# A change to a kernel

A Trainium2 kernel in Tile. Each change is traced through the code before it is run; then its result is given, and at the end why.

## The inputs

From the reference program:

~~~python
D_MODEL = 1024
BATCH = 1
SEQ = 256
DEPTH = 2
CHUNK = 64
Q_BLOCK = 128
NORM_EPS = 1e-6
POOL_WIDTH = D_MODEL // 4
POOL_GROUPS = 4
POOL_GROUP_DIM = POOL_WIDTH // POOL_GROUPS
POOL_WINDOWS = (2, 4, 8, 16)
CONV_WIDTH = D_MODEL // 4
CONV_K = 3
SGU_WIDTH = D_MODEL // 4
SGU_GROUPS = 4
SGU_GROUP_DIM = SGU_WIDTH // SGU_GROUPS
SGU_SEG = 128
DIFF_HEADS = 4
DIFF_QK_DIM = 64
DIFF_V_DIM = 2 * DIFF_QK_DIM
ATTN_WIDTH = DIFF_HEADS * DIFF_V_DIM
REL_BUCKETS = 32
REL_MAX_DIST = 128
N_SOFTMAX_MAPS = 2 * DIFF_HEADS
N_BRANCH = 4
D_FF = 2816
N_EXPERTS = 8
TOP_K = 2
D_FF_EXPERT = 3584
N_DENSE = (DEPTH + 1) // 2
N_MOE = DEPTH // 2
OFF_POOL = 0
OFF_CONV = OFF_POOL + POOL_WIDTH
OFF_SGU = OFF_CONV + 3 * CONV_WIDTH
OFF_ATTN = OFF_SGU + 2 * SGU_WIDTH
OFF_GATE = OFF_ATTN + 3 * ATTN_WIDTH
IN_COLS = OFF_GATE + N_BRANCH * D_MODEL
kernel_name = "hybrid_pool_conv_sgu_diffattn_moe"
~~~

The reference program's inputs, by name, type and shape:

~~~text
x: float32 [1, 256, 1024]
rel_bias: float32 [32, 8]
norm1_g: float32 [2, 1024]
w_in: float32 [2, 1024, 7168]
pool_w: float32 [2, 4, 64, 64]
pool_scale: float32 [2, 256]
conv_w: float32 [2, 3, 256]
sgu_ln_g: float32 [2, 256]
sgu_w: float32 [2, 4, 128, 128]
sgu_b: float32 [2, 4, 128]
q_norm_g: float32 [2, 64]
k_norm_g: float32 [2, 64]
diff_lambda: float32 [2, 4, 64]
subln_g: float32 [2, 128]
w_branch_pool: float32 [2, 256, 1024]
w_branch_conv: float32 [2, 256, 1024]
w_branch_sgu: float32 [2, 256, 1024]
w_branch_attn: float32 [2, 512, 1024]
w_out: float32 [2, 1024, 1024]
norm2_g: float32 [2, 1024]
ffn_w_gate_up: float32 [1, 1024, 5632]
ffn_w_down: float32 [1, 2816, 1024]
router_w: float32 [1, 1024, 8]
moe_w_gate_up: float32 [1, 8, 1024, 7168]
moe_w_down: float32 [1, 8, 3584, 1024]
~~~

## The kernel

This version passes the check below. Parts that the changes do not touch are left out, as marked.

~~~python
import math
from contextlib import ExitStack
import numpy as np
import concourse.bass as bass
import concourse.tile as tile
from concourse import mybir
from concourse._compat import with_exitstack
F32 = mybir.dt.float32
F32R = mybir.dt.float32r
I32 = mybir.dt.int32
U32 = mybir.dt.uint32
AF = mybir.ActivationFunctionType
OP = mybir.AluOpType
AX = mybir.AxisListType
S = 256
D = 1024
KT = 8
HEADS = 4
OFF_POOL, OFF_CONV, OFF_SGU, OFF_ATTN, OFF_GATE = 0, 256, 1024, 1536, 3072
IN_COLS = 7168
D_FF = 2816
FE = 3584
NE = 8
EPS = 1e-6
NEG = -1e30
RAW_BUFS = 8
AHEAD = 4
HL_BUFS = 6
@with_exitstack
def trunk(ctx: ExitStack, tc: tile.TileContext, x, rel_bias, norm1_g, w_in, pool_w, pool_scale,
# ... lines 31 to 35 left out
    mm = nc.tensor.matmul
    V = nc.vector
    A = nc.scalar
    const = ctx.enter_context(tc.tile_pool(name="const", bufs=1))
    rawp = ctx.enter_context(tc.tile_pool(name="raw", bufs=RAW_BUFS))
    hlp = ctx.enter_context(tc.tile_pool(name="hl", bufs=HL_BUFS))
    psm = ctx.enter_context(tc.tile_pool(name="psm", bufs=4, space=bass.MemoryType.PSUM))
    dram = ctx.enter_context(tc.tile_pool(name="scratch", bufs=1, space=bass.MemoryType.DRAM))
    ctx.enter_context(tc.manual_schedule())
    def cols(w, c0):
        return (w[:, c0:c0 + 256].rearrange("(k p) c -> p k c", p=128), (8, 256))
    def rows(w, r0):
        return (w[r0:r0 + 256, :].rearrange("(k p) c -> p k c", p=128), (2, 1024))
    def wide(w, half, c0):
        return (w[half * 512:half * 512 + 512, c0:c0 + 512].rearrange("(k p) c -> p k c", p=128), (4, 512))
    blocks = []
    for l in range(2):
        def gates(b):
            return [cols(w_in[l], OFF_GATE + b * D + 256 * i) for i in range(4)]
        def projection(w):
            return [rows(w[l], 256 * i) for i in range(w.shape[1] // 256)]
# ... lines 57 to 71 left out
    GE = FE // 512
    NG = NE * GE
    def expert_blocks():
        for i in range(NG + 1):
            if i < NG:
                e, j = divmod(i, GE)
                for c0 in (512 * j, FE + 512 * j):
                    blocks.extend([wide(moe_w_gate_up[0, e], 0, c0), wide(moe_w_gate_up[0, e], 1, c0)])
            if i:
                e, j = divmod(i - 1, GE)
                blocks.extend([rows(moe_w_down[0, e], 512 * j), rows(moe_w_down[0, e], 512 * j + 256)])
# ... lines 83 to 86 left out
    def prep(u):
# ... lines 88 to 90 left out
        if half == 0:
            raw[i] = rawp.tile([128, a, c], F32, tag="raw", name="raw")
# ... lines 93 to 99 left out
        h = hlp.tile([128, a // 2, c], F32R, tag="h", name="wh")
        lo = hlp.tile([128, a // 2, c], F32R, tag="l", name="wl")
# ... lines 102 to 104 left out
    def nxt():
        u = pos["use"]
        pos["use"] += 1
        while pos["prep"] <= min(u + AHEAD, 2 * len(blocks) - 1):
            prep(pos["prep"])
            pos["prep"] += 1
        return ready.pop(u)
    def mm3(o, lh, ll, rh, rl, start, stop):
        mm(o, lh, rh, start=start, stop=False, skip_group_check=True)
        mm(o, lh, rl, start=False, stop=False, skip_group_check=True)
        mm(o, ll, rh, start=False, stop=stop, skip_group_check=True)
    loaded = {"set": None}
    TANH_SETS = ("exp_and_others", "gelu_and_others", "silu_and_others")
    def act_set(*names):
        if loaded["set"] not in names:
            A.preload_act_table_set(names[0])
            loaded["set"] = names[0]
    LN_EXP = "natural_log_exp_and_others"
    psa = {}
    def bank(tag="mm"):
        return (psm if tag == "mm" else psa["p"]).tile([128, 512], F32, tag=tag, name=tag)
    vrow = const.tile([128, 128], F32, name="vrow")
    nc.gpsimd.memset(vrow, 0.0)
    A.dma_start(vrow[0:16], norm1_g.rearrange("l (k p) -> (l k) p", p=128))
    def vector_rows():
        A.dma_start(vrow[16:32], norm2_g.rearrange("l (k p) -> (l k) p", p=128))
        A.dma_start(vrow[32:36], pool_scale.rearrange("l (k p) -> (l k) p", p=128))
        A.dma_start(vrow[36:48], conv_w.rearrange("l j (k p) -> (l j k) p", p=128))
        A.dma_start(vrow[48:50], subln_g)
        for h in range(2):
            A.dma_start(vrow[50:52, h * 64:h * 64 + 64], q_norm_g)
            A.dma_start(vrow[52:54, h * 64:h * 64 + 64], k_norm_g)
    jp = const.tile([128, 128], F32, name="jp")
    nc.gpsimd.iota(jp, pattern=[[1, 128]], base=0, channel_multiplier=-1,
                   allow_small_or_imprecise_dtypes=True)
    ident = const.tile([128, 128], F32, name="ident")
    V.tensor_scalar(ident, jp, 0.0, None, op0=OP.is_equal)
    ones = const.tile([128, 128], F32, name="ones")
    V.memset(ones, 1.0)
    epsc = const.tile([128, 1], F32, name="epsc")
    V.memset(epsc, EPS)
    hT = const.tile([128, KT, S], F32, name="hT")
    cv = const.tile([128, 128], F32, name="cv")
    g2c = cv[:, 24:32]
    dense = ExitStack()
    dw = dense.enter_context(tc.tile_pool(name="dense", bufs=1))
    psa["p"] = dense.enter_context(tc.tile_pool(name="psa", bufs=4, space=bass.MemoryType.PSUM))
    xt = dw.tile([128, 2, D], F32, tag="merged", name="xt")
    x2 = x[0].rearrange("(i p) d -> p i d", p=128)
    for i in range(2):
        nc.sync.dma_start(xt[:, i], x2[:, i])
    for i in range(2):
        for half in range(2):
            ps = bank()
            for j in range(4):
                nc.tensor.transpose(ps[:, j * 128:j * 128 + 128],
                                    xt[:, i, (half * 4 + j) * 128:(half * 4 + j + 1) * 128], ident)
            V.tensor_copy(hT[:, half * 4:half * 4 + 4, i * 128:i * 128 + 128],
                          ps.rearrange("p (k t) -> p k t", k=4))
    ps = bank()
# ... lines 165 to 167 left out
    pair = const.tile([128, 2], F32, name="pair")
# ... lines 169 to 171 left out
    count = const.tile([128, 2, 16], F32, name="count")
    nc.gpsimd.dma_start(count, c_count)
    xh = const.tile([128, KT, S], F32R, tag="xh", name="xh")
    xl = const.tile([128, KT, S], F32R, tag="xl", name="xl")
    rb = dw.tile([128, S], F32, name="rb")
    def bc2(t):
        return t[:, None, :].to_broadcast([128, 2, S])
    def v2(ps):
        return ps.rearrange("p (n t) -> p n t", n=2)
    def newton(r, r0, v, t):
        V.scalar_tensor_tensor(t, v, -0.5, r0, op0=OP.mult, op1=OP.mult)
        V.tensor_mul(t, t, r0)
        V.scalar_tensor_tensor(r, t, 1.5, r0, op0=OP.add, op1=OP.mult)
    def rs_begin(name, ss, n, r2=None):
        shape = list(ss.shape)
        v = dw.tile(shape, F32, tag=f"rs_{name}_v", name=f"rs_{name}_v")
        y = dw.tile(shape, F32, tag=f"rs_{name}_y", name=f"rs_{name}_y")
        t = dw.tile(shape, F32, tag=f"rs_{name}_t", name=f"rs_{name}_t")
        r = dw.tile(shape, F32, tag=f"rs_{name}_r", name=f"rs_{name}_r")
        if r2 is None:
            V.tensor_scalar(v, ss, 1.0 / n, EPS, op0=OP.mult, op1=OP.add)
        else:
            V.tensor_mul(v, ss, r2)
            V.tensor_scalar(v, v, 1.0 / n, EPS, op0=OP.mult, op1=OP.add)
        act_set(LN_EXP)
        A.activation(y, v, AF.Ln)
        A.activation(y, y, AF.Exp, scale=-0.5)
        return r, y, v, t
    def rs_end(rs):
        newton(*rs)
        return rs[0]
    def work(i, pad=0):
        return dw.tile([128, 2, S + pad], F32, tag=f"w{i}", name=f"w{i}")
    sqs = {}
    def norm_in(b, g):
        for k in (2 * b, 2 * b + 1):
            A.activation(xh[:, k], hT[:, k], AF.Copy, scale=g[:, k:k + 1])
            V.scalar_tensor_tensor(xl[:, k], hT[:, k], g[:, k:k + 1], xh[:, k].bitcast(F32),
                                   op0=OP.mult, op1=OP.subtract)
    def norm_sq():
        for b in range(4):
            sqs[b] = work(b)
            A.activation(sqs[b], hT[:, 2 * b:2 * b + 2], AF.Square)
            if b % 2:
                V.tensor_add(sqs[b], sqs[b], sqs[b - 1])
        V.tensor_add(sqs[3], sqs[3], sqs[1])
    nr = {}
    def norm_a():
        ps = bank()
        for i in range(2):
            for n in range(2):
                mm(ps[:, i:i + 1], sqs[3][:, n, i * 128:i * 128 + 128], ones[:, 0:1], start=(n == 0), stop=(n == 1))
        nr["rs"] = rs_begin("n", ps[:, 0:2], D)
        nr["tok"] = rs_end(nr["rs"])
    def norm_b():
        ps = bank()
        for i in range(2):
            nc.tensor.transpose(ps[:, i * 128:i * 128 + 128], nr["tok"][:, i:i + 1].to_broadcast([128, 128]), ident)
        V.tensor_copy(rb, ps[:, 0:S])
    def cm_block(ps):
        for half in range(2):
            h, lo = nxt()
            for kk in range(4):
                k = half * 4 + kk
                for n in range(2):
                    c = slice(n * 128, n * 128 + 128)
                    mm3(ps[:, n * S:n * S + S], h[:, kk, c], lo[:, kk, c], xh[:, k], xl[:, k],
                        k == 0 and n == 0, k == KT - 1)
    def tm_block(ps):
        for half in range(2):
            h, lo = nxt()
            for kk in range(4):
                k = half * 4 + kk
                for i in range(2):
                    t = slice(i * 128, i * 128 + 128)
                    mm3(ps[:, i * S:i * S + S], xh[:, k, t], xl[:, k, t], h[:, kk], lo[:, kk],
                        k == 0 and i == 0, k == KT - 1)
    def row_block(accs, yh, yl, k0, first, last, hook=None):
        def part(b, k, w):
            for n in range(2):
                c = slice((2 * b + n) * 128, (2 * b + n + 1) * 128)
                mm3(accs[b][:, n * S:n * S + S], w[0][:, 0, c], w[1][:, 0, c], yh[:, k0 + k], yl[:, k0 + k],
                    first and n == 0 and k == 0, last and k == 1)
        w = [nxt(), nxt()]
        for b in range(4):
            for k in range(2):
                part(b, k, w[k])
            if hook:
                hook(b)
    for b in range(4):
        norm_in(b, cv[:, 0:8])
    norm_sq()
    bias = dw.tile([128, 8, 256], F32, name="bias")
    def make_bias():
        oneh = dw.tile([32, 384], F32, tag="at", name="oneh")
        nc.gpsimd.dma_start(oneh, c_bucket)
        rbt = dw.tile([32, 8], F32, name="rbt")
        nc.gpsimd.dma_start(rbt, rel_bias)
        flip = dw.tile([128, 128], F32, tag="osq1", name="flip")
        jq = dw.tile([128, 128], F32, tag="osq0", name="jq")
        nc.gpsimd.iota(jq, pattern=[[1, 128]], base=-127, channel_multiplier=1,
                       allow_small_or_imprecise_dtypes=True)
        V.tensor_scalar(flip, jq, 0.0, None, op0=OP.is_equal)
        ps = bank()
        mm(ps[0:8, :384], rbt, oneh, start=True, stop=True)
        vb = dw.tile([8, 384], F32, tag="e", name="vb")
        V.tensor_copy(vb, ps[0:8, :384])
        sc = dram.tile([8, 384], F32, name="relb")
        nc.gpsimd.dma_start(sc, vb)
        tmp = dw.tile([128, 8, 256], F32, tag="merged", name="brev")
        nc.gpsimd.dma_start(tmp, bass.AP(tensor=sc.tensor, offset=sc.offset, ap=[[1, 128], [384, 8], [1, 256]]))
        return flip, tmp
    def place_bias(p):
        def f():
            flip, tmp = flip_tmp
            ps = bank()
            mm(ps, flip, tmp[:, 2 * p:2 * p + 2].rearrange("p m k -> p (m k)"), start=True, stop=True)
            A.copy(bias[:, 2 * p:2 * p + 2], ps.rearrange("p (m k) -> p m k", m=2))
            nc.gpsimd.memset(bias[0:64, 2 * p:2 * p + 2, 192:256], NEG)
        return f
    flip_tmp = make_bias()
    def vector_columns():
        ps = bank()
        nc.tensor.transpose(ps[:, 0:128], vrow, ident)
        V.tensor_copy(cv[:, 16:128], ps[:, 16:128])
    def token_mix(l, done):
        lam_init = 0.8 - 0.6 * math.exp(-0.3 * l)
        g1 = cv[:, l * 8:l * 8 + 8]
        psc = cv[:, 32 + 2 * l:34 + 2 * l]
        cw = cv[:, 36 + 6 * l:42 + 6 * l]
        small = {}
        def loads():
            dl = dw.tile([128, 4, 64], F32, name="dl")
            nc.gpsimd.dma_start(dl, bass.AP(tensor=diff_lambda.tensor, offset=diff_lambda.offset + l * 256,
                                            ap=[[0, 128], [64, 4], [1, 64]]))
            sw = dw.tile([128, 4, 128], F32, name="sw")
            nc.gpsimd.dma_start(sw, sgu_w[l].rearrange("g p q -> p g q"))
            pw = dw.tile([128, 2, 128], F32, name="pw")
            nc.gpsimd.memset(pw, 0.0)
            lg = dw.tile([128, 256], F32, name="lg")
            sb = dw.tile([128, 2, 128], F32, name="sb")
            for s in range(2):
                h = slice(s * 64, s * 64 + 64)
                nc.gpsimd.dma_start(pw[h, :, h], pool_w[l, s:4:2].rearrange("t c d -> c t d"))
                nc.gpsimd.dma_start(sb[h], bass.AP(tensor=sgu_b.tensor, offset=sgu_b.offset + (l * 4 + s) * 128,
                                                   ap=[[0, 64], [256, 2], [1, 128]]))
            nc.gpsimd.dma_start(lg, bass.AP(tensor=sgu_ln_g.tensor, offset=sgu_ln_g.offset + l * 256,
                                            ap=[[0, 128], [1, 256]]))
            small.update(pw=pw, sw=sw, lg=lg, sb=sb, dl=dl)
        def prepare():
            dl = small["dl"]
            pr = dw.tile([128, 2, 64], F32, name="dlp")
            sm = dw.tile([128, 2], F32, name="dls")
            lam = dw.tile([128, 1], F32, name="lam")
            V.tensor_mul(pr, dl[:, 0:4:2], dl[:, 1:4:2])
            V.tensor_reduce(sm, pr, axis=AX.X, op=OP.add)
            act_set(LN_EXP, "exp_and_others")
            A.activation(sm, sm, AF.Exp)
            V.scalar_tensor_tensor(lam, sm[:, 0:1], lam_init, sm[:, 1:2], op0=OP.add, op1=OP.subtract)
            qg = dw.tile([128, 1], F32, name="qg")
            V.tensor_scalar(qg, cv[:, 50 + l:51 + l], 0.125, None, op0=OP.mult)
            sg = dw.tile([128, 1], F32, name="sg")
            V.tensor_scalar(sg, cv[:, 48 + l:49 + l], 1.0 - lam_init, None, op0=OP.mult)
            small.update(lam=lam, qg=qg, sg=sg)
        def sgu_weights():
            ps = bank()
            for g in range(4):
                nc.tensor.transpose(ps[:, g * 128:g * 128 + 128], small["sw"][:, g], ident)
            wt = dw.tile([128, 4, 128], F32, name="wt")
            V.tensor_copy(wt, ps.rearrange("p (g q) -> p g q", g=4))
            nc.gpsimd.affine_select(wt, wt, pattern=[[0, 4], [1, 128]], compare_op=OP.is_ge, fill=0.0,
                                    base=0, channel_multiplier=-1)
            small["wt"] = wt
        qk = [dw.tile([128, 4, S], F32, tag=n, name=n) for n in ("q", "k")]
        va = dw.tile([128, 2, 512], F32, name="va")
        qsq = {}
        def qk_evac(b):
            def f(ps):
                A.copy(qk[b // 2][:, 2 * (b % 2):2 * (b % 2) + 2], v2(ps))
                qsq[b] = work(b)
                A.activation(qsq[b], v2(ps), AF.Square)
            return f
        def qk_ss(w):
            def f():
                ps = bank()
                for t in range(4):
                    for i in range(2):
                        mm(ps[:, i * 8 + 2 * t:i * 8 + 2 * t + 2],
                           qsq[2 * w + t // 2][:, t % 2, i * 128:i * 128 + 128], pair, start=True, stop=True)
                r2 = dw.tile([128, 2], F32, name="r2")
                V.tensor_mul(r2, nr["tok"], nr["tok"])
                qsq["rs", w] = rs_begin("q", ps[:, 0:16].rearrange("p (i g) -> p i g", i=2), 64,
                                        r2[:, :, None].to_broadcast([128, 2, 8]))
            return f
        def qk_r(w):
            def f():
                r = rs_end(qsq["rs", w])
                V.tensor_mul(r, r, nr["tok"][:, :, None].to_broadcast([128, 2, 8]))
                x = qsq["r", w] = dw.tile([128, 2, 8, 64], F32, tag="ot", name="rx")
                for i in range(2):
                    A.copy(x[:, i], r[:, i, :, None].to_broadcast([128, 8, 64]))
            return f
        def qk_norm(w):
            def f():
                g = small["qg"] if w == 0 else cv[:, 52 + l:53 + l]
                r = qsq["r", w]
                for b in (2 * w, 2 * w + 1):
                    ps = bank()
                    for n in range(2):
                        t = 2 * (b - 2 * w) + n
                        for i in range(2):
                            nc.tensor.transpose(ps[:, n * S + i * 128:n * S + i * 128 + 128],
                                                r[:, i, 2 * t:2 * t + 2].rearrange("p g c -> p (g c)"), ident)
                    t = qk[w][:, 2 * (b % 2):2 * (b % 2) + 2]
                    V.scalar_tensor_tensor(t, t, g, v2(ps), op0=OP.mult, op1=OP.mult)
            return f
        def va_evac(b):
            def f(ps):
                for i in range(2):
                    A.activation(va[:, i, b * 256:b * 256 + 256], ps[:, i * S:i * S + S], AF.Copy,
                                 scale=nr["tok"][:, i:i + 1])
            return f
        att = {}
        halves = ((0, 256), (256, 384))
        def att_s(h, m):
            def f():
                if m == 0:
                    att[h] = (dw.tile([128, 2, 384], F32, tag="e", name="e"),
                              dw.tile([128, 2, 2], F32, tag="mx", name="mx", bufs=2),
                              dw.tile([128, 2, 2], F32, tag="sm", name="sm", bufs=2))
                e, mx, sm = att[h]
                ps = bank()
                r = slice(m * 64, m * 64 + 64)
                mm(ps[:, 0:256], qk[0][r, h, 128:256], qk[1][r, h, :], start=True, stop=True)
                mm(ps[:, 256:384], qk[0][r, h, 0:128], qk[1][r, h, 0:128], start=True, stop=True)
                V.tensor_add(e[:, m, 0:256], ps[:, 0:256], bias[:, 2 * h + m])
                V.tensor_add(e[:, m, 256:384], ps[:, 256:384], bias[:, 2 * h + m, 128:256])
                act_set("exp_and_others")
                for i, (a, z) in enumerate(halves):
                    V.tensor_reduce(mx[:, m, i:i + 1], e[:, m, a:z], axis=AX.X, op=OP.max, negate=True)
                    A.activation(e[:, m, a:z], e[:, m, a:z], AF.Exp, bias=mx[:, m, i:i + 1],
                                 accum_out=sm[:, m, i:i + 1])
            return f
        def att_d(h):
            def f():
                e, mx, sm = att[h]
                V.reciprocal(sm, sm)
                V.tensor_scalar(sm[:, 1], sm[:, 1], small["lam"], None, op0=OP.mult)
                for i, (a, z) in enumerate(halves):
                    V.tensor_scalar(e[:, 1, a:z], e[:, 1, a:z], sm[:, 1, i:i + 1], None, op0=OP.mult)
                for i, (a, z) in enumerate(halves):
                    V.scalar_tensor_tensor(e[:, 0, a:z], e[:, 0, a:z], sm[:, 0, i:i + 1], e[:, 1, a:z],
                                           op0=OP.mult, op1=OP.subtract)
                att[h] = e
            return f
        def att_t(h):
            def f():
                e = att[h]
                ps = bank()
                for j, c in enumerate((256, 0, 128)):
                    nc.tensor.transpose(ps[:, j * 128:j * 128 + 128], e[:, 0, c:c + 128], ident)
                at = dw.tile([128, 384], F32, tag="at", name="at")
                A.copy(at, ps[:, :384])
                att[h] = at
            return f
        def att_o(h):
            def f():
                if h == 0:
                    att["o"] = dw.tile([128, 4, S], F32, tag="ot", name="ot")
                ot = att["o"]
                at = att[h]
                ps = bank()
                c = slice(h * 128, h * 128 + 128)
                mm(ps[:, 0:256], va[:, 0, c], at[:, 0:256], start=True, stop=False, skip_group_check=True)
                mm(ps[:, 128:256], va[:, 1, c], at[:, 256:384], start=False, stop=True, skip_group_check=True)
                s = dw.tile([128, S], F32, tag=f"osq{h % 2}", name="osq")
                A.copy(ot[:, h], ps[:, :S])
                A.activation(s, ps[:, :S], AF.Square)
                att[h] = s
            return f
        def att_ss(p):
            def f():
                ps = bank()
                for a in range(2):
                    for i in range(2):
                        mm(ps[:, 2 * a + i:2 * a + i + 1], att[2 * p + a][:, i * 128:i * 128 + 128], ones[:, 0:1],
                           start=True, stop=True)
                att["rs"] = rs_begin("o", ps[:, 0:4], 128)
            return f
        def att_r():
            att["r"] = rs_end(att["rs"])
        def att_n(p):
            def f():
                ps = bank()
                for a in range(2):
                    for i in range(2):
                        nc.tensor.transpose(ps[:, a * S + i * 128:a * S + i * 128 + 128],
                                            att["r"][:, 2 * a + i:2 * a + i + 1].to_broadcast([128, 128]), ident)
                o = att["o"][:, 2 * p:2 * p + 2]
                V.scalar_tensor_tensor(o, o, small["sg"], v2(ps), op0=OP.mult, op1=OP.mult)
            return f
        def att_split(p):
            def f():
                if p == 0:
                    att["y"] = [dw.tile([128, 4, S], F32R, tag=n, name="yd" + n) for n in ("q", "k")]
                yd, ydl = att["y"]
                o, h = att["o"][:, 2 * p:2 * p + 2], yd[:, 2 * p:2 * p + 2]
                A.copy(h, o)
                V.tensor_sub(ydl[:, 2 * p:2 * p + 2], o, h.bitcast(F32))
            return f
        w = {}
        ys = {}
        def split(key, src):
            ys[key] = (dw.tile([128, 2, S], F32R, tag="ysh", name="ysh"),
                       dw.tile([128, 2, S], F32R, tag="ysl", name="ysl"))
            A.copy(ys[key][0], src)
            V.tensor_sub(ys[key][1], src, ys[key][0].bitcast(F32))
        def pool_evac(ps):
            for i, n in enumerate(("pa", "p2", "p4")):
                w[n] = work(i, 16)
                nc.gpsimd.memset(w[n][:, :, 0:16], 0.0)
            V.tensor_mul(w["pa"][:, :, 16:], v2(ps), bc2(rb))
        def pool_sums():
            e = 16 + S
            lo, hi = slice(0, 64), slice(64, 128)
            pa, p2, p4 = w["pa"], w["p2"], w["p4"]
            pd = w["pd"] = work(3)
            def take(part, t, src, win):
                V.tensor_mul(pd[part, t, 0:16], src[part, t, 16:32], count[part, t])
                V.scalar_tensor_tensor(pd[part, t, 16:], src[part, t, 32:], 1.0 / win, pa[part, t, 32:],
                                       op0=OP.mult, op1=OP.subtract)
# ... lines 503 to 511 left out
        def pool_mix():
            ps = bank()
            for t in range(2):
                mm(ps[:, t * S:t * S + S], small["pw"][:, t], w["pd"][:, t], start=True, stop=True)
            for t in range(2):
                A.activation(w["pd"][:, t], ps[:, t * S:t * S + S], AF.Copy, scale=psc[:, t:t + 1])
        def conv_b(ps):
            w["cb"] = work(0)
            V.tensor_mul(w["cb"], v2(ps), bc2(rb))
        def conv_c(ps):
            w["cc"] = work(1)
            V.tensor_mul(w["cc"], v2(ps), bc2(rb))
        def conv_h(ps):
            cz = w["cz"] = work(2, 16)
            nc.gpsimd.memset(cz[:, :, 0:2], 0.0)
            V.tensor_mul(cz[:, :, 2:2 + S], v2(ps), bc2(rb))
            V.tensor_mul(cz[:, :, 2:2 + S], cz[:, :, 2:2 + S], w["cc"])
        def conv_mix():
            cc, cz = w["cc"], w["cz"]
            for t in range(2):
                V.tensor_scalar(cc[:, t], cz[:, t, 0:S], cw[:, t:t + 1], None, op0=OP.mult)
                V.scalar_tensor_tensor(cc[:, t], cz[:, t, 1:S + 1], cw[:, 2 + t:3 + t], cc[:, t],
                                       op0=OP.mult, op1=OP.add)
                V.scalar_tensor_tensor(cc[:, t], cz[:, t, 2:S + 2], cw[:, 4 + t:5 + t], cc[:, t],
                                       op0=OP.mult, op1=OP.add)
            V.tensor_mul(cc, cc, w["cb"])
        vs = dw.tile([128, 4, 2], F32, name="vs")
        def u_evac(ps):
            u = w["u"] = work(0)
            V.tensor_mul(u, v2(ps), bc2(rb))
            act_set("gelu_and_others")
            A.activation(u, u, AF.Gelu)
        def v_evac(ps):
            vn = w["vn"] = work(1)
            act_set("gelu_and_others")
            for i in range(2):
                A.activation(vn[:, i], ps[:, i * S:i * S + S], AF.Gelu, scale=nr["tok"][:, i:i + 1],
                             accum_out=vs[:, 0, i:i + 1])
        def v_norm():
            vn = w["vn"]
            V.tensor_scalar(vs[:, 0], vs[:, 0], 1.0 / 256, None, op0=OP.mult)
            s = work(2)
            for i in range(2):
                V.tensor_scalar(vn[:, i], vn[:, i], vs[:, 0, i:i + 1], None, op0=OP.subtract)
                A.activation(s[:, i], vn[:, i], AF.Square, accum_out=vs[:, 1, i:i + 1])
        def v_rs():
            w["rs"] = rs_begin("v", vs[:, 1], 256)
        def v_scale():
            vn, r = w["vn"], rs_end(w["rs"])
            for i in range(2):
                V.scalar_tensor_tensor(vn[:, i], vn[:, i], r[:, i:i + 1], small["lg"],
                                       op0=OP.mult, op1=OP.mult)
        def sgu_mix():
            vn, u = w["vn"], w["u"]
            ps = bank()
            for t in range(2):
                for s in range(2):
                    g = 2 * t + s
                    for n in range(2):
                        mm(ps[s * 64:s * 64 + 64, t * S + n * 128:t * S + n * 128 + 128],
                           vn[:, n, g * 64:g * 64 + 64], small["wt"][:, g], start=True, stop=True)
            sv = work(3)
            for t in range(2):
                V.tensor_add(sv[:, t].rearrange("p (n q) -> p n q", n=2),
                             ps[:, t * S:t * S + S].rearrange("p (n q) -> p n q", n=2),
                             small["sb"][:, t:t + 1, :].to_broadcast([128, 2, 128]))
            V.tensor_mul(u, u, sv)
        acc = {}
        def project(yh, yl, n):
            acc["p"] = [bank("ac") for _ in range(4)]
            for j in range(n):
                row_block(acc["p"], yh, yl, 2 * j, j == 0, j == n - 1)
        def gate_evac(b, j):
            def f(ps):
                if b == 0 and j == 0:
                    acc["m"] = dw.tile([128, KT, S], F32, tag="merged", name="merged")
                g = acc["g"] = dw.tile([128, 2, S], F32, tag="gate", name="gate", bufs=2)
                V.tensor_mul(g, v2(ps), bc2(rb))
                act_set(*TANH_SETS)
                A.activation(g, g, AF.Tanh, scale=0.5)
            return f
        def gate_merge(b, j):
            g = acc["g"]
            m = acc["m"][:, 2 * j:2 * j + 2]
            if b == 0:
                V.scalar_tensor_tensor(m, g, 1.0, v2(acc["p"][j]), op0=OP.add, op1=OP.mult)
            else:
                V.scalar_tensor_tensor(g, g, 1.0, v2(acc["p"][j]), op0=OP.add, op1=OP.mult)
                V.tensor_add(m, m, g)
        def merged_split(j):
            m = acc["m"][:, 2 * j:2 * j + 2]
            A.copy(xh[:, 2 * j:2 * j + 2], m)
            V.tensor_sub(xl[:, 2 * j:2 * j + 2], m, xh[:, 2 * j:2 * j + 2].bitcast(F32))
        side = {}
        def at(i, *fs):
            side.setdefault(i, []).extend(fs)
        at(2, qk_ss(0))
        at(3, qk_r(0))
        at(3, *((vector_columns, prepare) if l == 0 else (prepare,)))
        at(4, qk_norm(0), qk_ss(1))
        at(5, qk_r(1), sgu_weights)
# ... lines 613 to 639 left out
        def after():
            nonlocal n
            for f in side.pop(n, []):
                f()
            n += 1
        def block(f, kind=cm_block, first=(), last=()):
            ps = bank()
            kind(ps)
            for s in first:
                s()
            f(ps)
            after()
            for s in last:
                s()
        def gates(b):
            for j in range(4):
                block(gate_evac(b, j), first=[lambda: merged_split(0)] if b == 3 and j == 3 else (),
                      last=[lambda: gate_merge(b, j)])
# ... lines 658 to 682 left out
        for j in range(4):
            row_block(accs, xh, xl, 2 * j, j == 0, j == 3, residual(accs, 0.5, done) if j == 3 else None)
    def residual(accs, scale, done):
        def f(b):
            V.scalar_tensor_tensor(hT[:, 2 * b:2 * b + 2], v2(accs[b]), scale, hT[:, 2 * b:2 * b + 2],
                                   op0=OP.mult, op1=OP.add)
            done(b)
        return f
    def then_norm(g):
        def done(b):
            if b:
                norm_in(b - 1, g)
            if b == 3:
                norm_in(3, g)
                norm_sq()
        return done
    def ffn(done):
# ... lines 700 to 702 left out
        for j in range(n + 1):
            if j < n:
                pg = bank()
                cm_block(pg)
                if j == 0:
                    norm_a()
                tg = work(j % 2)
                tu = work(2 + j % 2)
                act_set("silu_and_others")
                if j:
                    V.tensor_mul(tg, v2(pg), bc2(rb))
                    A.activation(tg, tg, AF.Silu)
                pu = bank()
                cm_block(pu)
                if j == 0:
                    norm_b()
                    V.tensor_mul(tg, v2(pg), bc2(rb))
                    A.activation(tg, tg, AF.Silu)
                V.tensor_mul(tu, v2(pu), bc2(rb))
                V.tensor_mul(tu, tu, tg)
                ah = dw.tile([128, 2, S], F32R, tag="gate", name="ah", bufs=2)
                al = dw.tile([128, 2, S], F32R, tag=("ysh", "ysl")[j % 2], name="al")
                A.copy(ah, tu)
                V.tensor_sub(al, tu, ah.bitcast(F32))
                act[j] = (ah, al)
            if j:
                row_block(accs, *act.pop(j - 1), 0, j == 1, j == n, residual(accs, 1.0, done) if j == n else None)
    token_mix(0, then_norm(cv[:, 16:24]))
    ffn(then_norm(cv[:, 8:16]))
    moe = ctx.enter_context(ExitStack())
    rwg = const.tile([128, KT, NE], F32, name="rwg")
    nc.gpsimd.dma_start(rwg, router_w[0].rearrange("(k p) e -> p k e", p=128))
    V.tensor_mul(rwg, rwg, g2c[:, :, None].to_broadcast([128, KT, NE]))
    iota8 = const.tile([128, NE], F32, name="iota8")
    nc.gpsimd.iota(iota8, pattern=[[1, NE]], base=0, channel_multiplier=0, allow_small_or_imprecise_dtypes=True)
    tri = const.tile([128, 128], F32, name="tri")
    V.tensor_scalar(tri, jp, 0.0, None, op0=OP.is_gt)
    slots = const.tile([128, 128], F32, name="slots")
    nc.gpsimd.iota(slots, pattern=[[1, 128]], base=0, channel_multiplier=0, allow_small_or_imprecise_dtypes=True)
    ssq = const.tile([128, 2, 2], F32, name="ssq")
    th = const.tile([128, 2, D], F32R, tag="xh", name="th")
    tl = const.tile([128, 2, D], F32R, tag="xl", name="tl")
    tok = {}
    def logits(b):
        if b == 0:
            tok["l"] = bank("ac")
        for k in (2 * b, 2 * b + 1):
            for i in range(2):
                mm(tok["l"][:, i * 8:i * 8 + 8], hT[:, k, i * 128:i * 128 + 128], rwg[:, k],
                   start=(i == 0 and k == 0), stop=(k == KT - 1), skip_group_check=True)
    def to_tokens(half):
        for i in range(2):
            ps = tok[half, i] = bank("ac" if i + 2 * half < 3 else "mm")
            for j in range(4):
                nc.tensor.transpose(ps[:, j * 128:j * 128 + 128],
                                    hT[:, half * 4 + j, i * 128:i * 128 + 128], ident)
    def tok_hi(half, i):
        c = slice(half * 512, half * 512 + 512)
        A.copy(th[:, i, c], tok[half, i])
    def tok_lo(half, i):
        c = slice(half * 512, half * 512 + 512)
        V.tensor_sub(tl[:, i, c], tok[half, i], th[:, i, c].bitcast(F32))
    def tok_sq(half, i):
        s = dw.tile([128, 2, S], F32, tag=f"w{i}", name="tsq")
        A.activation(s.rearrange("p n t -> p (n t)"), tok[half, i], AF.Square, accum_out=ssq[:, half, i:i + 1])
    def routed(b):
        if b:
            logits(b - 1)
        if b == 2:
            to_tokens(0)
        if b == 3:
            for i in range(2):
                tok_hi(0, i)
                tok_lo(0, i)
# ... lines 777 to 779 left out
    lg = const.tile([128, 2, NE], F32, name="lg")
    V.tensor_copy(lg, tok["l"][:, 0:16].rearrange("p (i e) -> p i e", i=2))
    top = const.tile([128, 2, 8], F32, name="top")
    idx = const.tile([128, 2, 8], U32, name="idx")
    idf = const.tile([128, 2, 2], F32, name="idf")
    msk = const.tile([128, 2, 2, NE], F32, name="msk")
    M = const.tile([128, 2, NE], F32, name="M")
# ... lines 787 to 797 left out
    tok_lo(1, 0)
    mm(pp[:, 0:8], tri, M[:, 0], start=True, stop=False, skip_group_check=True)
    mm(pp[:, 8:16], ones, M[:, 0], start=False, stop=False, skip_group_check=True)
    mm(pp[:, 8:16], tri, M[:, 1], start=False, stop=True, skip_group_check=True)
    posm = const.tile([128, 2, NE], F32, name="posm")
    V.tensor_scalar(posm, M, -4096.0, 4096.0, op0=OP.mult, op1=OP.add)
    V.tensor_add(posm, posm, pp[:, 0:16].rearrange("p (i e) -> p i e", i=2))
    for half in range(2):
        for i in range(2):
            tok_sq(half, i)
    dense.close()
    md = moe.enter_context(tc.tile_pool(name="moe", bufs=1, reuse_waits="tile"))
    psy = moe.enter_context(tc.tile_pool(name="psy", bufs=2, space=bass.MemoryType.PSUM))
    sel = {}
    def one_hot(p, src):
        s = md.tile([128, 2, 256], F32R, tag="sel", name="sel", bufs=2)
        for i in range(2):
            for a in range(2):
                V.tensor_scalar(s[:, i, a * 128:a * 128 + 128], slots, src[:, i, 2 * p + a:2 * p + a + 1], None,
                                op0=OP.is_equal)
        return s
    XH, XL = {}, {}
    def gather(p):
        s = sel[p]
        XH[p] = md.tile([128, KT, 256], F32R, tag="gxh", name="gxh", bufs=2)
        XL[p] = md.tile([128, KT, 256], F32R, tag="gxl", name="gxl", bufs=2)
        for kk in range(4):
            gather_part(p, kk)
    def gather_part(p, kk):
        s = sel[p]
        ps = bank()
        for n in range(2):
# ... lines 830 to 832 left out
            for i in range(2):
                mm(o, th[:, i, c], s[:, i], start=(n == 0 and i == 0), stop=False, skip_group_check=True)
                mm(o, tl[:, i, c], s[:, i], start=False, stop=(i == 1), skip_group_check=True)
        for n in range(2):
            k = 2 * kk + n
            o = ps[:, n * 256:n * 256 + 256]
            A.activation(XH[p][:, k], o, AF.Copy, scale=g2c[:, k:k + 1])
            V.scalar_tensor_tensor(XL[p][:, k], o, g2c[:, k:k + 1], XH[p][:, k].bitcast(F32),
                                   op0=OP.mult, op1=OP.subtract)
    sel[0] = one_hot(0, posm)
    tok_lo(1, 1)
    gather(0)
    st = md.tile([128, 8, 2], F32, name="st")
    tab = md.tile([128, 2, NE, 2], F32, name="tab")
    def token_table():
        V.tensor_add(st[:, 7], ssq[:, 0], ssq[:, 1])
        V.tensor_scalar(st[:, 0], st[:, 7], 1.0 / D, EPS, op0=OP.mult, op1=OP.add)
        act_set(LN_EXP)
        A.activation(st[:, 1], st[:, 0], AF.Ln)
        A.activation(st[:, 1], st[:, 1], AF.Exp, scale=-0.5)
        newton(st[:, 2], st[:, 1], st[:, 0], st[:, 3])
        V.tensor_sub(st[:, 4], top[:, :, 1], top[:, :, 0])
# ... lines 855 to 859 left out
        for i in range(2):
            V.tensor_copy(tab[:, i, :, 0], st[:, 2, i:i + 1].to_broadcast([128, NE]))
            V.tensor_scalar(tab[:, i, :, 1], msk[:, i, 0], st[:, 5, i:i + 1], None, op0=OP.mult)
            V.scalar_tensor_tensor(tab[:, i, :, 1], msk[:, i, 1], st[:, 6, i:i + 1], tab[:, i, :, 1],
                                   op0=OP.mult, op1=OP.add)
    slot_rw = {}
    ST = {}
    def pair_meta(p):
        s = sel[p]
        sf = s.bitcast(F32)
        ps = psy.tile([128, 512], F32, tag="tr", name="tr")
        rw = md.tile([128, 2, 2], F32, tag="rw", name="rw", bufs=2)
        for a in range(2):
            for i in range(2):
                mm(ps[:, 2 * a:2 * a + 2], sf[:, i, a * 128:a * 128 + 128], tab[:, i, 2 * p + a],
                   start=(a == 0 and i == 0), stop=(i == 1), skip_group_check=True)
        V.tensor_copy(rw, ps[:, 0:4].rearrange("p (a c) -> p a c", a=2))
        ps = psy.tile([128, 512], F32, tag="tr", name="tr")
# ... lines 878 to 881 left out
        t = md.tile([128, 2, 256], F32R, tag="selt", name="selt", bufs=2)
        A.copy(t, ps.rearrange("p (a t) -> p a t", a=2))
        for a in range(2):
            slot_rw[2 * p + a] = rw[:, a]
            ST[2 * p + a] = t[:, a]
    most = md.tile([128, 1], F32, name="most")
    mosti = md.tile([128, 1], I32, name="mosti")
    def count_tokens():
        pc = psy.tile([128, 512], F32, tag="tr", name="tr")
        mm(pc[:, 0:8], ones, M[:, 0], start=True, stop=False)
        mm(pc[:, 0:8], ones, M[:, 1], start=False, stop=True)
        V.tensor_reduce(most, pc[:, 0:8], axis=AX.X, op=OP.max)
        V.tensor_copy(mosti, most)
    h2 = md.tile([128, 2, D], F32, name="h2")
    acts = {}
    yacc = {}
    def up(e, meta=None):
        p, a = divmod(e, 2)
        xa = slice(a * 128, a * 128 + 128)
        res = []
        for w in range(2):
            ps = bank()
            for part in range(4):
                h, lo = nxt()
                if meta and w == 0 and part == 2:
                    meta[0]()
                for kk in range(2):
                    k = part * 2 + kk
                    mm3(ps, XH[p][:, k, xa], XL[p][:, k, xa], h[:, kk], lo[:, kk], k == 0, k == KT - 1)
            res.append(ps)
            if w == 0:
                if meta:
                    meta[1]()
                tg = md.tile([128, 512], F32, tag="tg", name="tg")
                act_set("silu_and_others")
                A.activation(tg, ps, AF.Silu, scale=slot_rw[e][:, 0:1])
        ta = md.tile([128, 512], F32, tag="ta", name="ta")
        V.scalar_tensor_tensor(ta, res[1], slot_rw[e][:, 0:1], tg, op0=OP.mult, op1=OP.mult)
        return ta
    def flip_act(ta):
        ps = psy.tile([128, 512], F32, tag="tr", name="tr")
        for j in range(4):
            nc.tensor.transpose(ps[:, j * 128:j * 128 + 128], ta[:, j * 128:j * 128 + 128], ident)
        ah = md.tile([128, 4, 128], F32R, tag="ah", name="ah")
        al = md.tile([128, 4, 128], F32R, tag="al", name="al")
        A.copy(ah, ps.rearrange("p (j t) -> p j t", j=4))
        V.tensor_sub(al, ps.rearrange("p (j t) -> p j t", j=4), ah.bitcast(F32))
        return ah, al
    def down(e, j, ah, al):
        if j == 0:
            yacc[e] = [psy.tile([128, 512], F32, tag=f"y{n}", name="y", bufs=1) for n in range(2)]
        for f in range(4):
            h, lo = nxt()
            for n in range(2):
                c = slice(n * 512, n * 512 + 512)
                mm3(yacc[e][n], ah[:, f], al[:, f], h[:, 0, c], lo[:, 0, c], j == 0 and f == 0,
                    j == GE - 1 and f == 3)
    YS = {}
    def y_out(e):
        w = slot_rw[e][:, 1:2]
        yh = md.tile([128, D], F32R, tag="yh", name="yh")
        yl = md.tile([128, D], F32R, tag="yl", name="yl")
        for n in range(2):
            c = slice(n * 512, n * 512 + 512)
            A.activation(yh[:, c], yacc[e][n], AF.Copy, scale=w)
            V.scalar_tensor_tensor(yl[:, c], yacc[e][n], w, yh[:, c].bitcast(F32),
                                   op0=OP.mult, op1=OP.subtract)
        YS[e] = (yh, yl)
    def scatter(e, part):
        yh, yl = YS[e]
        n, i = divmod(part, 2)
        c = slice(n * 512, n * 512 + 512)
        ps = psy.tile([128, 512], F32, tag="tr", name="tr")
        mm(ps, ST[e][:, i * 128:i * 128 + 128], yh[:, c], start=True, stop=False)
        mm(ps, ST[e][:, i * 128:i * 128 + 128], yl[:, c], start=False, stop=True)
        V.tensor_add(h2[:, i, c], h2[:, i, c], ps)
    o2 = out[0].rearrange("(i p) d -> p i d", p=128)
    def experts(src):
        first = src is posm
        for i in range(NG + 1):
            e, j = divmod(i, GE)
            if i < NG:
                ta = up(e, (token_table if first else lambda: None, lambda: pair_meta(0)) if i == 0 else None)
                if 1 <= j <= 4 and e:
                    scatter(e - 1, j - 1)
                if e % 2 == 1 and e + 1 < NE:
                    p = e // 2 + 1
                    if j == 2:
                        sel[p] = one_hot(p, src)
                        XH[p] = md.tile([128, KT, 256], F32R, tag="gxh", name="gxh", bufs=2)
                        XL[p] = md.tile([128, KT, 256], F32R, tag="gxl", name="gxl", bufs=2)
                    if j in (3, 4, 5, 6):
                        gather_part(p, j - 3)
                    if j == 5:
                        pair_meta(p)
            if i == 0 and first:
                nc.gpsimd.tensor_add(h2, th.bitcast(F32), tl.bitcast(F32))
            if i == 2 and first:
                count_tokens()
            if i:
                e1, j1 = divmod(i - 1, GE)
                down(e1, j1, *acts.pop(i - 1))
            if i < NG:
                acts[i] = flip_act(ta)
            if i and j1 == GE - 1:
                y_out(e1)
        for part in range(4):
            scatter(NE - 1, part)
        for n in range(2):
            for i in range(2):
                c = slice(n * 512, n * 512 + 512)
                (nc.sync if i == 0 else nc.scalar).dma_start(o2[:, i, c], h2[:, i, c])
    experts(posm)
    over = nc.values_load(mosti[0:1, 0:1], min_val=0, max_val=S)
    with tc.If(over > 128):
        expert_blocks()
        pos2 = md.tile([128, 2, NE], F32, name="pos2")
        V.tensor_scalar(pos2, posm, -128.0, None, op0=OP.add)
        sel[0] = one_hot(0, pos2)
        gather(0)
        experts(pos2)
    moe.close()
_INS = ['x', 'rel_bias', 'norm1_g', 'w_in', 'pool_w', 'pool_scale', 'conv_w', 'sgu_ln_g', 'sgu_w', 'sgu_b',
# ... lines 1005 to 1007 left out
_OUTS = [((1, 256, 1024), 'float32')]
def _shape_constants():
    edges = (8, 12, 16, 23, 32, 46, 64, 91)
    bucket = np.zeros((32, 384), np.float32)
    for c in range(383):
        rel = c - 255
        n = abs(rel)
        b = n if n < 8 else 7 + sum(n >= x for x in edges)
        bucket[b + (16 if rel > 0 else 0), c] = 1.0
    count = np.zeros((128, 2, 16), np.float32)
    for t in range(2):
# ... lines 1019 to 1022 left out
def kernel(**inputs):
# ... lines 1024 to 1029 left out
    for name, a in given.items():
        a = np.ascontiguousarray(a)
        arrays[f"in_{name}_dram"] = a
        args.append(nc.dram_tensor(f"in_{name}_dram", a.shape, mybir.dt.from_np(a.dtype), kind="ExternalInput").ap())
    for i, (shape, dtype) in enumerate(_OUTS):
        args.append(nc.dram_tensor(f"out_{i}_dram", shape, mybir.dt.from_np(np.dtype(dtype)),
# ... lines 1036 to 1041 left out
~~~

## The check

Each version is built for the chip and then run in the instruction-level simulator with its race detector on. The run must end, and the outputs must be finite and agree with the reference within bounds. A version can fail by a data race, a semaphore race, a deadlock, NaN or inf, wrong values, a read of memory that it has not written, or a refusal by the build. The simulator fills memory that was never written with NaN and refuses most reads of bytes that still belong to an earlier tile. Tile gives a tile its slot at its first write; tiles of one tag take their slots in the order in which the code first writes them, while other ready work may be reordered; a deadlock over slots is found when the kernel is built. The race detector takes semaphore waits and drains, with what follows from them, as order. Queue order serves between TensorE's matmuls and transposes, except in the row-tile case below; on another engine it does not order a compute instruction's write after an earlier compute instruction's read, whatever the distance. It also counts as data races, when nothing orders them, two engines on one PSUM bank and 32-partition quadrant, reads included; two matmuls from different row tiles of one tiling mode into one bank and quadrant; and two Pool instructions in which different Q7 cores both read or both write the same 16 partitions, the cores being counted from each operand's start partition. A wait on an engine's compute instruction covers its earlier compute instructions. Most reads of SBUF or PSUM bytes last written under another tensor's name are refused, padding included.

## Change 1, to the kernel above

~~~diff
--- before.py
+++ after.py
@@ -899,22 +899,26 @@
         p, a = divmod(e, 2)
         xa = slice(a * 128, a * 128 + 128)
         res = []
+        def gate():
+            tg = md.tile([128, 512], F32, tag="tg", name="tg")
+            act_set("silu_and_others")
+            A.activation(tg, res[0], AF.Silu, scale=slot_rw[e][:, 0:1])
+            return tg
         for w in range(2):
             ps = bank()
+            res.append(ps)
             for part in range(4):
                 h, lo = nxt()
-                if meta and w == 0 and part == 2:
+                if meta and w == 1 and part == 1:
                     meta[0]()
                 for kk in range(2):
                     k = part * 2 + kk
                     mm3(ps, XH[p][:, k, xa], XL[p][:, k, xa], h[:, kk], lo[:, kk], k == 0, k == KT - 1)
-            res.append(ps)
-            if w == 0:
-                if meta:
-                    meta[1]()
-                tg = md.tile([128, 512], F32, tag="tg", name="tg")
-                act_set("silu_and_others")
-                A.activation(tg, ps, AF.Silu, scale=slot_rw[e][:, 0:1])
+            if w == 0 and not meta:
+                tg = gate()
+        if meta:
+            meta[1]()
+            tg = gate()
         ta = md.tile([128, 512], F32, tag="ta", name="ta")
         V.scalar_tensor_tensor(ta, res[1], slot_rw[e][:, 0:1], tg, op0=OP.mult, op1=OP.mult)
         return ta
@@ -922,16 +926,18 @@
         ps = psy.tile([128, 512], F32, tag="tr", name="tr")
         for j in range(4):
             nc.tensor.transpose(ps[:, j * 128:j * 128 + 128], ta[:, j * 128:j * 128 + 128], ident)
-        ah = md.tile([128, 4, 128], F32R, tag="ah", name="ah")
-        al = md.tile([128, 4, 128], F32R, tag="al", name="al")
+        ah = md.tile([128, 4, 128], F32R, tag="ah", name="ah", bufs=2)
+        al = md.tile([128, 4, 128], F32R, tag="al", name="al", bufs=2)
         A.copy(ah, ps.rearrange("p (j t) -> p j t", j=4))
         V.tensor_sub(al, ps.rearrange("p (j t) -> p j t", j=4), ah.bitcast(F32))
         return ah, al
-    def down(e, j, ah, al):
+    def down(e, j, ah, al, mid):
         if j == 0:
             yacc[e] = [psy.tile([128, 512], F32, tag=f"y{n}", name="y", bufs=1) for n in range(2)]
         for f in range(4):
             h, lo = nxt()
+            if f == 2:
+                mid()
             for n in range(2):
                 c = slice(n * 512, n * 512 + 512)
                 mm3(yacc[e][n], ah[:, f], al[:, f], h[:, 0, c], lo[:, 0, c], j == 0 and f == 0,
@@ -978,11 +984,14 @@
                 nc.gpsimd.tensor_add(h2, th.bitcast(F32), tl.bitcast(F32))
             if i == 2 and first:
                 count_tokens()
+            def flip():
+                if i < NG:
+                    acts[i] = flip_act(ta)
             if i:
                 e1, j1 = divmod(i - 1, GE)
-                down(e1, j1, *acts.pop(i - 1))
-            if i < NG:
-                acts[i] = flip_act(ta)
+                down(e1, j1, *acts.pop(i - 1), flip)
+            else:
+                flip()
             if i and j1 == GE - 1:
                 y_out(e1)
         for part in range(4):
~~~

### Trace

1. The hunks, in the diff's order.
 - `up`: the Silu moves into `gate()` reading `res[0]`; `res.append(ps)` moves to just after `bank()`. For `meta`, `token_table` moves to w=1, part 1, and `pair_meta(0)` and `gate()` move after both weight loops. Touches tags `mm`, `tg`, `tr`, `rw`, `selt`, and the activation table state.
 - `flip_act`: tags `ah` and `al` get `bufs=2` in pool `md`.
 - `down`: takes `mid`, called at f=2 after `nxt()`.
 - `experts`: `flip()` is passed to `down`; at i=0 it is called directly.

2. Does a name go unbound or stale in `up`? For `meta=None`, w=0 finishes, `gate()` reads `res[0]`, already appended, and sets `tg`. For `meta`, w=0 skips it, w=1 runs, `meta[1]()` fills `slot_rw[0]` and `slot_rw[1]`, then `gate()` reads `slot_rw[0]`. Both `tg` and `res[1]` exist before the final multiply. Every name has its writer.

3. Does holding `res[0]` longer starve the `mm` banks? `psm` has 4 slots. At i=0, `res[0]` and `res[1]` take two, and `gather(0)`'s four banks were evacuated by its own Activation and Vector reads, which wait for nothing later. `pair_meta` draws from `psy` tag `tr` (2 slots), not `psm`. `psy` holds tr×2 + y0 + y1 = 4 banks, and with `psm` 4 that is 8 of 8, as before. No slot cycle here.

4. Is `tab` written before `pair_meta` reads it? `token_table` at w=1 part 1 writes `st` and `tab`; `pair_meta(0)` comes after part 3. Lines 855-859 are left out, but their place inside `token_table` moves as a whole. The table set goes to `LN_EXP` in `token_table`, then `gate()` calls `act_set("silu_and_others")` before the Silu. On the second pass `meta[0]` is an empty lambda and the recorded set is already silu. Each activation has its set requested ahead of it.

5. Does `flip()` inside `down` take the right `ta`? At i=1, `up(0)` sets `ta`, `acts.pop(0)` is evaluated before the call, and at f=2 `flip` stores `acts[1]`. At i=28 (e=4, j=0), `down(3, 6, ...)` runs and the flip stores `acts[28]`. At i=NG=56, `flip` does nothing and `down(7, 6)` uses `acts[55]`. The closure reads the present `i` and `ta`, as it runs within the same trip.

6. Would one slot of `ah` deadlock, and do two suffice? At i=1 the new `ah` is written between f=1 and f=3 of a `down` still reading `acts[0]`. With two slots, `acts[1]` takes the other; at i=2 `acts[2]` takes slot 0, last read by f=3 of trip 1, which is earlier on TensorE. The transposes write a `tr` bank while the `y0` and `y1` groups stay open in other banks, so no zero region is shared. Tile's wait covers the copies before f=0 of the next trip. The order is sound, provided both slots fit.

7. Do `nxt()` results survive the inserted work? At f=2 `h, lo` come from `nxt()` before `mid()`, and `flip_act` takes no weight tile. The count per `down` stays 4 and per `up` 8. The `h` and `l` rotation is unchanged.

8. Is there SBUF for the extra slots? `[128, 4, 128]` F32R is 2048 bytes per partition, so two tags grow by 4096. The total has to be added in bytes.
 - `raw`: 8×256×4 = 8192, ×8 = 65536.
 - `hl`: 4×256×4 = 4096, two tags ×6 = 49152.
 - `const`, large: `hT` 8192, `xh`/`th` 8192, `xl`/`tl` 8192 = 24576.
 - `const`, 512 each: `vrow`, `jp`, `ident`, `ones`, `cv`, `tri`, `slots` = 3584.
 - `const`, small: `count` 128, `rwg` 256, `msk` 128, `lg`, `top`, `idx`, `M`, `posm` 64 each, `iota8` 32, `ssq` 16, `idf` 16, `pair` 8, `epsc` 4 = 908 unpadded.
 - `md`, large, with the change: `sel` 2×2048, `gxh` 2×8192, `gxl` 2×8192, `selt` 2×2048, `h2` 8192, `tg` 2048, `ta` 2048, `ah` 4096, `al` 4096, `yh` 4096, `yl` 4096 = 69632.
 - `md`, small: `st` 64, `tab` 128, `rw` 2×16, `most` 4, `mosti` 4, `pos2` 64 = 296 unpadded.

 Sum: 65536 + 49152 + 24576 + 3584 + 908 + 69632 + 296 = 213684 bytes.

9. Against what limit? The Trainium skill's SBUF page gives 224 KiB active on trn2 less 16 KiB of descriptor scratch, about 208 KiB usable, which is 212992 bytes. The sum is 692 bytes over even unpadded. Without the change it is 209588, which leaves 3404 bytes: consistent with the passing version, and less than the 4096 added. Left-out lines (165-171, 787-797) could only add tiles to `const`. Part of `kernel`, where the builder object is made, is left out, so a smaller scratch cannot be excluded by the printed lines; the kernel issues many `nc.gpsimd` DMAs, which use that scratch.

10. Could pools share space to escape this? `dense.close()` runs before `md` opens, so `dw` is not in the sum. `const`, `raw` and `hl` are entered on `ctx` and stay open while `md` is open. `psm` and `psy` are PSUM, `scratch` is DRAM. No other SBUF pool is released before `md`.

11. Weighing. The reordering in `up`, `down` and `experts` holds: names, banks, tables and slots close. The second slot of `ah` and `al` overruns the partition by roughly 0.7 KiB or more, met when the build places the pools, before any run. The remaining doubt is the exact budget the builder uses. The forecast is a refusal for lack of space.

Verdict before the run: the build refuses it (chance of passing: 23 in 100).

### Result

The version was refused by the build.

~~~text
ValueError: Not enough space for pool "moe" with 68.375 kb per partition, max_allocated=0 in MemoryType.SB. There was 67.375 kb per partition left
  Pool allocated at kernel.py:809
  line 1047, in kernel: trunk(tc, *args)
~~~

## Trying a fix

Steps 8 and 9 found it: pool "moe" wants 68.375 kb, 67.375 are left, and the second `ah` and `al` slots add 4. A repair must free 1 kb; writing the product over `tg` drops `ta`'s 2 kb and keeps both double slots.

~~~diff
--- before.py
+++ after.py
@@ -920,7 +920,6 @@
             meta[1]()
             tg = gate()
-        ta = md.tile([128, 512], F32, tag="ta", name="ta")
-        V.scalar_tensor_tensor(ta, res[1], slot_rw[e][:, 0:1], tg, op0=OP.mult, op1=OP.mult)
-        return ta
+        V.scalar_tensor_tensor(tg, res[1], slot_rw[e][:, 0:1], tg, op0=OP.mult, op1=OP.mult)
+        return tg
     def flip_act(ta):
         ps = psy.tile([128, 512], F32, tag="tr", name="tr")
~~~

The pool falls to 66.375 kb against 67.375. The in-place product reads and writes equal elements, as `conv_mix` already does with `cc`. The single `tg` slot now lives until the transposes in `flip_act`, which the code places before the next trip's Silu, so no slot cycle arises. What remains is a fault that the refusal hid, in the moved flip or the moved metadata; banks and table sets appear to close, so that weighs little. Chance of passing: 88 in 100.

The patched version passed the check.

The run confirms that the build accepts the pool and that the check finds no fault with `tg` in both roles; the patched version was not run on a chip. The patch cures the fault for the check and keeps every part of the change. The next Silu into `tg` now also waits for the transposes of the product, but it gives up no overlap by that: TensorE runs those transposes before the matmuls whose bank that Silu reads. One slot for `sel` would free 2048 bytes as well.

## Why change 1 failed

The rule is the build's, as its message shows: a pool's whole size, every slot of every tag, must fit in what the open pools leave of a partition. Before the change `md` took 65920 bytes (64.375 kb), with its small tiles rounded up to 32 bytes each, so 3072 bytes were spare. That margin protected the kernel and is smaller than the growth.

On a chip. The build refuses this version, so no program exists and nothing reaches a chip.

The trace in hindsight. The forecast was right. Steps 8 and 9 decided it, by the right cause: the bytes of `md` beside the pools that stay open.

Step 9 is false where it says that the version without the change "leaves 3404 bytes". By the message 3072 remained: 68992 left less 65920 needed. The difference comes from 32-byte rounding and from space outside the printed tiles, and 3072 is still below 4096.

Its "692 bytes over" was marked as unpadded; the true excess is 1024. The other sums recount correctly.

The message settles the doubt about the exact budget that step 9 took from left-out lines. The refused version never ran, so steps 2 to 7 were untested there. The patched version keeps the reordering in `up`, `down` and `experts` and both second slots, and its pass bears those steps out, except that `tg` now also holds the product.

To carry over. When a change raises `bufs` on a tile tag, compute slot bytes times added slots and compare that with what the pool has left, adding all pools open at that point with each small tile rounded up to 32 bytes.
